# A change to a kernel

A Trainium2 kernel in Tile. Each change is traced through the code before it is run; then its result is given, and at the end why.

## The inputs

From the reference program:

~~~python
D_MODEL = 2048
BATCH = 1
SEQ = 256
DEPTH = 1
GDN_HEADS = 8
GDN_DK = 128
GDN_DV = 128
GDN_CONV = 4
GDN_CHUNK = 64
FOX_HEADS = 8
FOX_DH = 128
FOX_BLOCK = 128
MEM_LEN = 256
MEM_HEADS = 4
MEM_DH = 256
D_FF = 4 * D_MODEL
N_BRANCH = 3
EPS = 1e-6
GDN_QK = GDN_HEADS * GDN_DK
GDN_V = GDN_HEADS * GDN_DV
GDN_QKV = 2 * GDN_QK + GDN_V
FOX_W = FOX_HEADS * FOX_DH
MEM_W = MEM_HEADS * MEM_DH
IN_SPLITS = (GDN_QKV, GDN_V, GDN_HEADS, GDN_HEADS, FOX_W, FOX_W, FOX_W, FOX_HEADS, MEM_W, N_BRANCH * D_MODEL)
D_IN = 2 * GDN_QK + 2 * GDN_V + 2 * GDN_HEADS + 3 * FOX_W + FOX_HEADS + MEM_W + N_BRANCH * D_MODEL
kernel_name = "hybrid_gdn_fox_memory_block"
_drawn_inputs = setup_inputs
def setup_inputs(seed: int = 0) -> dict:
    key = jax.random.key(seed)
    ks = jax.random.split(key, 24)
    L, D = DEPTH, D_MODEL
    nrm = lambda k, shape, fan_in: jax.random.normal(k, shape, jnp.float32) * (fan_in ** -0.5)
    gain = lambda k, shape: 1.0 + 0.02 * jax.random.normal(k, shape, jnp.float32)
    a_log = jnp.log(jax.random.uniform(ks[5], (L, GDN_HEADS), jnp.float32, 1.0, 16.0))
    dt = jnp.exp(jax.random.uniform(ks[6], (L, GDN_HEADS), jnp.float32, np.log(1e-3), np.log(1e-1)))
    dt_bias = dt + jnp.log(-jnp.expm1(-dt))
    return {
        "x": jax.random.normal(ks[0], (BATCH, SEQ, D), jnp.float32),
        "mem": jax.random.normal(ks[1], (BATCH, MEM_LEN, D), jnp.float32),
        "g_mix": gain(ks[2], (L, D)),
        "w_in": nrm(ks[3], (L, D, D_IN), D),
        "conv_w": nrm(ks[4], (L, GDN_CONV, GDN_QKV), GDN_CONV),
        "a_log": a_log,
        "dt_bias": dt_bias,
        "gdn_norm_g": gain(ks[7], (L, GDN_DV)),
        "fox_b_f": jax.random.uniform(ks[8], (L, FOX_HEADS), jnp.float32, 1.0, 4.0),
        "fox_q_norm": gain(ks[9], (L, FOX_DH)),
        "fox_k_norm": gain(ks[10], (L, FOX_DH)),
        "g_mem": gain(ks[11], (L, D)),
        "w_mem_kv": nrm(ks[12], (L, D, 2 * MEM_W), D),
        "mem_q_norm": gain(ks[13], (L, MEM_DH)),
        "mem_k_norm": gain(ks[14], (L, MEM_DH)),
        "w_up_gdn": nrm(ks[15], (L, GDN_V, D), GDN_V),
        "w_up_fox": nrm(ks[16], (L, FOX_W, D), FOX_W),
        "w_up_mem": nrm(ks[17], (L, MEM_W, D), MEM_W),
        "w_out": nrm(ks[18], (L, D, D), D),
        "g_mlp": gain(ks[19], (L, D)),
        "w_ff1": nrm(ks[20], (L, D, D_FF), D),
        "w_ff2": nrm(ks[21], (L, D_FF, D), D_FF),
    }
def setup_inputs(seed=0):
    import zlib
    import numpy as np
    out = dict(_drawn_inputs(seed))
    spreads = {}
    factors = {'g_mix': 4.197,
     'gdn_norm_g': 8.0,
     'fox_q_norm': 8.0,
     'fox_k_norm': 8.0,
     'g_mem': 8.0,
     'mem_q_norm': 8.0,
     'mem_k_norm': 8.0,
     'g_mlp': 3.354}
    for name, (base, spread) in spreads.items():
        noise = np.random.default_rng([zlib.crc32(name.encode()), seed]).standard_normal(out[name].shape)
        drawn = base * np.exp(spread * noise) if base else spread * noise
        out[name] = __import__('jax').numpy.asarray(drawn.astype(out[name].dtype))
    for name, factor in factors.items():
        out[name] = (out[name] * factor).astype(out[name].dtype)
    return out
~~~

## The kernel

This version passes the check below.

~~~python
from contextlib import ExitStack
import numpy as np
import concourse.bass as bass
import concourse.tile as tile
from concourse import mybir
from concourse._compat import with_exitstack
F32 = mybir.dt.float32
F32R = mybir.dt.float32r
AF = mybir.ActivationFunctionType
ALU = mybir.AluOpType
AX = mybir.AxisListType
P = 128
D = 2048
S = 256
KT = D // P
H = 8
DFF = 4 * D
EPS = 1e-6
NEG = -1e30
C_GX, C_GM, C_GL, C_CONV = 0, 16, 32, 48
C_GDN, C_FQ, C_FK, C_MQ, C_MK, C_BIAS, C_ALOG = 144, 145, 146, 147, 149, 151, 152
NPK = 153
K_ID, K_ONE, K_GMASK, K_FMASK, K_M32, K_TBD, K_PBD, K_EV, K_OD, K_RST = (
    0, 128, 256, 640, 1024, 1152, 1156, 1160, 1161, 1162)
NCST = K_RST + 256
N4, N2, NT = 23, 6, 3
NWF, NHI, NLO = 4, 5, 5
XB = 3
PRI = 100
@with_exitstack
def body(ctx: ExitStack, tc: tile.TileContext, I, out, dbg=None):
    nc = tc.nc
    cp = ctx.enter_context(tc.tile_pool(name="cp", bufs=1))
    wp = ctx.enter_context(tc.tile_pool(name="wp", bufs=3))
    s4 = ctx.enter_context(tc.tile_pool(name="s4", bufs=N4))
    s2p = ctx.enter_context(tc.tile_pool(name="s2p", bufs=N2))
    tp = ctx.enter_context(tc.tile_pool(name="tp", bufs=2))
    sp = ctx.enter_context(tc.tile_pool(name="sp", bufs=1))
    pacc = ctx.enter_context(tc.tile_pool(name="pacc", bufs=4, space=bass.MemoryType.PSUM))
    psm = ctx.enter_context(tc.tile_pool(name="psm", bufs=4, space=bass.MemoryType.PSUM))
    dr = ctx.enter_context(tc.tile_pool(name="dr", bufs=1, space=bass.MemoryType.DRAM))
    cnt = [0]
    def nm(s):
        cnt[0] += 1
        return f"{s}{cnt[0]}"
    def t4(name, shape=(P, 4, 256), dt=F32):
        return s4.tile(list(shape), dt, tag="s4", name=nm(name))
    def t2(name, shape=(P, 2, 256), dt=F32):
        return s2p.tile(list(shape), dt, tag="s2", name=nm(name))
    class Blocks:
        def __init__(self, name, n=8, dt=F32):
            self.t = [t4(name, dt=dt) for _ in range(n // 4)]
        def __getitem__(self, k):
            if isinstance(k, slice):
                return self.t[k.start // 4][:, k.start % 4:k.start % 4 + k.stop - k.start, :]
            return self.t[k // 4][:, k % 4, :]
    class Split:
        def __init__(self, name, n=8):
            self.h, self.l = Blocks(name + "h", n, F32R), Blocks(name + "l", n, F32R)
        def __call__(self, k):
            return self.h[k], self.l[k]
    class Pairs:
        def __init__(self, name, n):
            self.t = [t4(name, (P, 2, 2, 256), F32R) for _ in range(n // 2)]
        def __call__(self, k):
            t = self.t[k // 2]
            return t[:, k % 2, 0, :], t[:, k % 2, 1, :]
        def both(self, k):
            return self.t[k // 2][:, k % 2].rearrange("p a t -> p (a t)")
    def sm():
        return psm.tile([P, 512], F32, tag="sm", name=nm("sm"))
    def acc():
        return pacc.tile([P, 512], F32, tag="acc", name=nm("acc"))
    def tap(name, ap):
        if dbg is not None and name in dbg:
            nc.sync.dma_start(dbg[name], ap)
    mm = nc.tensor.matmul
    V, A, G = nc.vector, nc.scalar, nc.gpsimd
    pk = cp.tile([P, NPK], F32, name="pk")
    cst = cp.tile([P, NCST], F32, name="cst")
    nc.sync.dma_start(pk, I["pk"])
    ident = cst[:, K_ID:K_ID + 128]
    ones = cst[:, K_ONE:K_ONE + 128]
    pwt = cp.tile([P, 4], F32, name="pwt")
    for i, e in enumerate((-0.5, 0.5, -1.0)):
        G.memset(pwt[:, i:i + 1], e)
    def power(o, a, e):
        i = {-0.5: 0, 0.5: 1, -1.0: 2}[e]
        q = o.shape[0]
        n = o.shape[1]
        G.tensor_tensor(o, a, pwt[:q, i:i + 1].to_broadcast([q, n]), ALU.pow)
    bg = []
    def spawn(gen):
        bg.append(gen)
        return gen
    def spawn_now(gen):
        next(spawn(gen))
    def tick():
        for g in list(bg):
            if next(g, 0) == 0:
                bg.remove(g)
    def finish(gen):
        while gen in bg:
            if next(gen, 0) == 0:
                bg.remove(gen)
    def wtile(n=2048):
        return wp.tile([P, n], F32, tag="wf", name=nm("wf"), bufs=NWF)
    def split_half(w, i):
        n = w.shape[1] // 2
        c = w[:, i * n:i * n + n]
        hi = wp.tile([P, n], F32R, tag="whi", name=nm("whi"), bufs=NHI)
        lo = wp.tile([P, n], F32R, tag="wlo", name=nm("wlo"), bufs=NLO)
        A.copy(hi, c)
        V.tensor_tensor(lo, c, hi.bitcast(F32), ALU.subtract)
        return hi, lo
    def weights(src, ahead=PRI):
        with tc.high_priority(ahead):
            w = wtile(src.shape[1])
            nc.sync.dma_start(w, src)
            return [split_half(w, i) for i in range(2)]
    def gemm_a(srcs, act, evac, first=None, final=False):
        ps = [acc(), acc()]
        nk = len(srcs) * 4
        for c, src in enumerate(srcs):
            parts = weights(src) if first is None else first[c]
            order = [(k4, tb) for k4 in range(4) for tb in range(2)]
            if final and c == len(srcs) - 1:
                order.sort(key=lambda o: o[1])
            for k4, tb in order:
                k = c * 4 + k4
                xh, xl = act(k)
                wh, wl = (t[:, k4 % 2 * 512:k4 % 2 * 512 + 512] for t in parts[k4 // 2])
                t = slice(tb * 128, tb * 128 + 128)
                mm(ps[tb], xh[:, t], wh, start=(k == 0), stop=False)
                mm(ps[tb], xh[:, t], wl, start=False, stop=False)
                mm(ps[tb], xl[:, t], wh, start=False, stop=(k == nk - 1))
                if final and k == nk - 1:
                    evac(tb, ps[tb])
            tick()
        for tb in range(2):
            if not final:
                with tc.high_priority(PRI + 50):
                    evac(tb, ps[tb])
    def mm3(o, wh, wl, xh, xl, first, last):
        mm(o, wh, xh, start=first, stop=False)
        mm(o, wl, xh, start=False, stop=False)
        mm(o, wh, xl, start=False, stop=last)
    def gemm_b(srcs, act, dst):
        t = t2("lo")
        for f, src in enumerate(srcs):
            ps = acc()
            parts = weights(src)
            for k in range(KT):
                wh, wl = (t_[:, k % 8 * 128:k % 8 * 128 + 128] for t_ in parts[k // 8])
                ops = [(ps, wh, act.both(k)), (ps[:, 0:256], wl, act(k)[0])]
                if k == KT - 1:
                    ops.reverse()
                for i, (o, w, x) in enumerate(ops):
                    mm(o, w, x, start=(k == 0 and i == 0), stop=(k == KT - 1 and i == 1))
            tick()
            A.copy(t[:, f, :], ps[:, 256:512])
            V.tensor_tensor(dst[:, f, :], ps[:, 0:256], t[:, f, :], ALU.add)
    def gemm_b2(srcs, act, dst):
        t = t2("lo")
        ps = [acc(), acc()]
        with tc.high_priority(PRI):
            w = [wtile(src.shape[1]) for src in srcs]
            for w_, src in zip(w, srcs):
                nc.sync.dma_start(w_, src)
            halves = [[split_half(w_, i) for w_ in w] for i in range(2)]
        for k in range(KT):
            ops = []
            for f in range(2):
                wh, wl = (t_[:, k % 8 * 128:k % 8 * 128 + 128] for t_ in halves[k // 8][f])
                ops.append((f, ps[f], wh, act.both(k)))
                ops.append((f, ps[f][:, 0:256], wl, act(k)[0]))
            ops = ops[0::2] + ops[1::2] if k < KT - 1 else ops[1::2] + ops[0::2]
            for i, (f, o, w_, x) in enumerate(ops):
                mm(o, w_, x, start=(k == 0 and i < 2), stop=(k == KT - 1 and i >= 2))
            if k % 8 == 7:
                tick()
        for f in range(2):
            A.copy(t[:, f, :], ps[f][:, 256:512])
            V.tensor_tensor(dst[:, f, :], ps[f][:, 0:256], t[:, f, :], ALU.add)
    def turned(src, n=4):
        a = s2p.tile([P, 4, n, 32], F32, tag="turn", name=nm("ta"), bufs=NT)
        V.transpose(a, src.rearrange("p (c i b) -> p b c i", b=4, i=32))
        d = dr.tile([P, 4, n * 32], F32, tag=f"turn{n}", bufs=4, name=nm("turn"))
        nc.sync.dma_start(d, a.rearrange("p b c r -> p b (c r)"))
        b = s2p.tile([P, 4, n * 32], F32, tag="turn", name=nm("tb"), bufs=NT)
        nc.sync.dma_start(b, d.rearrange("(a q) b x -> (q b) a x", a=4))
        return b.rearrange("p a (c r) -> p c a r", c=n)
    def in_32(ap):
        return ap.rearrange("p c (a r) -> p c a r", a=4)
    def load_T(src, q):
        xt = t4("xt")
        nc.sync.dma_start(xt, src[:, q * 4:q * 4 + 4, :])
        return xt
    def split_scaled(dst, xt, q, gcol, rows=None, ks=range(4)):
        for k in ks:
            g = pk[:, gcol + q * 4 + k:gcol + q * 4 + k + 1]
            h, l = dst(q * 4 + k)
            if rows is None:
                A.activation(h, xt[:, k, :], AF.Copy, scale=g)
                V.scalar_tensor_tensor(l, xt[:, k, :], g, h.bitcast(F32), ALU.mult, ALU.subtract)
            else:
                V.scalar_tensor_tensor(xt[:, k, :], xt[:, k, :], g, rows, ALU.mult, ALU.mult)
                A.copy(h, xt[:, k, :])
                V.tensor_tensor(l, xt[:, k, :], h.bitcast(F32), ALU.subtract)
    def row_stats(name, src):
        ss = sp.tile([P, 2, 2], F32, name=nm(name))
        for tb in range(2):
            for i in range(2):
                xt = t4("xs", (P, 1024))
                nc.sync.dma_start(xt, src[tb][:, i * 1024:i * 1024 + 1024])
                A.activation(xt, xt, AF.Square, accum_out=ss[:, tb, i:i + 1])
            yield 1
        st = sp.tile([P, 2], F32, name=nm(name))
        V.tensor_reduce(st, ss, AX.X, ALU.add)
        V.tensor_scalar(st, st, 1.0 / D, EPS, ALU.mult, ALU.add)
        power(rstd[name], st, -0.5)
        yield 1
    rstd = {n: sp.tile([P, 2], F32, name="rstd_" + n) for n in ("m", "x")}
    rstd_m, rstd_x = rstd["m"], rstd["x"]
    rbc = cp.tile([P, 256], F32, name="rbc")
    mact, hact = Split("m", 16), Pairs("h", 16)
    xt0, w0 = t4("xt"), wtile()
    first = [[]]
    for i in range(2):
        nc.sync.dma_start(xt0[:, 2 * i:2 * i + 2, :], I["memT"][:, 2 * i:2 * i + 2, :])
        nc.sync.dma_start(w0[:, i * 1024:i * 1024 + 1024], I["w_kv"][0, 0][:, i * 1024:i * 1024 + 1024])
    for i in range(2):
        split_scaled(mact, xt0, 0, C_GM, ks=(2 * i, 2 * i + 1))
        first[0].append(split_half(w0, i))
    for q in range(1, 4):
        split_scaled(mact, load_T(I["memT"], q), q, C_GM)
        first.append(weights(I["w_kv"][0, q], 0))
    def prep_x():
        nc.sync.dma_start(cst, I["cst"])
        yield 1
        for _ in row_stats("m", I["mem"]):
            yield 1
        for _ in row_stats("x", I["x"]):
            yield 1
        pr = sm()
        for tb in range(2):
            dg = tp.tile([P, 128], F32, tag="dg", name=nm("dg"), bufs=1)
            V.tensor_scalar(dg, ident, rstd_x[:, tb:tb + 1], None, ALU.mult)
            mm(pr[:, tb * 128:tb * 128 + 128], ones, dg, start=True, stop=True)
        A.copy(rbc, pr[:, :256])
        yield 1
        for q in range(4):
            xt = load_T(I["xT"], q)
            for i in range(2):
                split_scaled(hact, xt, q, C_GX, rbc, ks=(2 * i, 2 * i + 1))
                yield 1
    gq = cp.tile([P, 3], F32, name="gq")
    V.tensor_scalar(gq[:, 0:1], pk[:, C_FQ:C_FQ + 1], 128 ** -0.5, None, ALU.mult)
    V.tensor_scalar(gq[:, 1:3], pk[:, C_MQ:C_MQ + 2], 256 ** -0.5, None, ALU.mult)
    def head_scale(ps, rs, nh, dh, f2):
        sc = {} if rs is None else {"scale": rs}
        f = tp.tile([P, 4], F32, tag="hnf", name=nm("hnf"), bufs=4)
        sq = t2("sq", (P, 512))
        if nh == 2:
            for h in range(2):
                A.activation(sq[:, h * dh:h * dh + dh], ps[:, h * dh:h * dh + dh], AF.Square, **sc,
                             accum_out=f[:, h:h + 1])
        else:
            A.activation(sq, ps, AF.Square, **sc)
            V.tensor_reduce(f[:, :nh], sq.rearrange("p (h d) -> p h d", h=nh), AX.X, ALU.add)
        V.tensor_scalar(f[:, :nh], f[:, :nh], 1.0 / dh, EPS, ALU.mult, ALU.add)
        power(f2, f[:, :nh], -0.5)
        if rs is not None:
            V.tensor_scalar(f2, f2, rs, None, ALU.mult)
    def heads_T(n, dst, tb, gains):
        pt = turned(n)
        yield 1
        yield 1
        ng = len(gains)
        for gi, g in enumerate(gains):
            A.activation(in_32(dst[:, gi:4:ng, tb * 128:tb * 128 + 128]), pt[:, gi:4:ng], AF.Copy, scale=g)
    def key_T(ps, rs, nh, dh, dst, tb, gains):
        f2 = tp.tile([P, 4], F32, tag="hnf2", name=nm("hnf2"), bufs=4)[:, :nh]
        head_scale(ps, rs, nh, dh, f2)
        n = t2("hn", (P, 512))
        V.tensor_tensor(n.rearrange("p (h d) -> p h d", h=nh), ps.rearrange("p (h d) -> p h d", h=nh),
                        f2.unsqueeze(2).to_broadcast([P, nh, dh]), ALU.mult)
        yield 1
        yield from heads_T(n, dst, tb, gains)
    def query_T(ps, rs, nh, dh, dst, tb, gains, f2):
        head_scale(ps, rs, nh, dh, f2)
        yield from heads_T(ps, dst, tb, gains)
    def split(o_h, o_l, ps):
        A.copy(o_h, ps)
        V.tensor_tensor(o_l, ps, o_h.bitcast(F32), ALU.subtract)
    kTm = [t4("kTm") for _ in range(2)]
    vm = [t4("vm", (P, 2, 512)) for _ in range(2)]
    bg_prep = spawn(prep_x())
    for g in range(2):
        def ev(tb, ps, g=g):
            spawn_now(key_T(ps, rstd_m[:, tb:tb + 1], 2, 256, kTm[g], tb,
                            [pk[:, C_MK + i:C_MK + i + 1] for i in range(2)]))
        gemm_a([I["w_kv"][g, c] for c in range(4)], mact, ev, first if g == 0 else None)
    for g in range(2):
        def ev(tb, ps, g=g):
            A.activation(vm[g][:, tb, :], ps, AF.Copy, scale=rstd_m[:, tb:tb + 1])
        gemm_a([I["w_kv"][2 + g, c] for c in range(4)], mact, ev)
    finish(bg_prep)
    qTm = [t4("qTm") for _ in range(2)]
    fqm = sp.tile([P, 2, 4], F32, name="fqm")
    oM = Split("oM")
    def mem_attn(h):
        pl = sm()
        for tb in range(2):
            for d in range(2):
                c = h % 2 * 2 + d
                mm(pl[:, tb * 256:tb * 256 + 256], qTm[h // 2][:, c, tb * 128:tb * 128 + 128],
                   kTm[h // 2][:, c, :], start=(d == 0), stop=(d == 1))
        L = t2("Lm", (P, 2, 2, 128))
        small = lambda n: tp.tile([P, 2], F32, tag=n, name=nm(n))
        mx, sv, rs = small("mmx"), small("msv"), small("mrs")
        V.tensor_reduce(mx, pl.rearrange("p (b k) -> p b k", b=2), AX.X, ALU.max, negate=True)
        V.tensor_tensor(mx, mx, fqm[:, :, h], ALU.mult)
        for tb in range(2):
            c = slice(tb * 256, tb * 256 + 256)
            A.activation(L[:, :, tb, :], pl[:, c].rearrange("p (b k) -> p b k", b=2), AF.Exp,
                         bias=mx[:, tb:tb + 1], scale=fqm[:, tb, h:h + 1], accum_out=sv[:, tb:tb + 1])
        V.reciprocal(rs, sv)
        for tb in range(2):
            V.tensor_scalar(L[:, :, tb, :], L[:, :, tb, :], rs[:, tb:tb + 1], None, ALU.mult)
        yield 1
        pt = turned(L.rearrange("p b c k -> p (b c k)"))
        yield 1
        yield 1
        pT = t2("pTm", (P, 512))
        A.copy(in_32(pT.rearrange("p (c t) -> p c t", c=4)), pt)
        yield 1
        po = sm()
        for d in range(2):
            for kb in range(2):
                w = h % 2 * 256 + d * 128
                mm(po[:, d * 256:d * 256 + 256], vm[h // 2][:, kb, w:w + 128],
                   pT[:, kb * 256:kb * 256 + 256], start=(kb == 0), stop=(kb == 1))
        split(oM.h[2 * h:2 * h + 2], oM.l[2 * h:2 * h + 2], po.rearrange("p (a t) -> p a t", a=2))
    def mem_heads():
        for h in range(4):
            for _ in mem_attn(h):
                yield 1
            yield 1
    NR = 96
    E = []
    colb = sp.tile([P, 2, 8], F32, name="colb")
    colc = sp.tile([P, 2, 8], F32, name="colc")
    colt = sp.tile([P, 8, 6], F32, name="colt")
    d_row = dr.tile([16, 256], F32, name="d_row")
    def head_scalars():
        pssm = sm()
        wsm = weights(I["w_small"])
        for k in range(KT):
            wh, wl = (t[:, k % 8 * NR:k % 8 * NR + NR] for t in wsm[k // 8])
            mm3(pssm[:NR, :256], wh, wl, *hact(k), k == 0, k == KT - 1)
        rows = [t4("rows", (NR, 4, 256)) for _ in range(2)]
        t_, e_, u_, w_ = (rows[0][:, i, :] for i in range(4))
        r_, mn, bc = (rows[1][:, i, :] for i in range(3))
        beta, cum = bc[0:32], bc
        V.memset(bc[32:64], 0.0)
        V.tensor_scalar(t_, pssm[:NR, :256], pk[:NR, C_BIAS:C_BIAS + 1], None, ALU.add)
        A.activation(e_, t_, AF.Abs)
        A.activation(e_, e_, AF.Exp, scale=-1.0)
        V.tensor_scalar(u_, e_, 1.0, None, ALU.add)
        V.reciprocal(r_, u_)
        V.scalar_tensor_tensor(w_, u_, -1.0, e_, ALU.add, ALU.subtract)
        V.tensor_tensor(w_, w_, r_, ALU.mult)
        A.activation(e_, u_, AF.Ln)
        V.tensor_tensor(w_, e_, w_, ALU.subtract)
        V.tensor_scalar(mn, t_, 0.0, None, ALU.min)
        A.activation(beta, mn[0:32, :], AF.Exp)
        V.tensor_tensor(beta, beta, r_[0:32, :], ALU.mult)
        V.tensor_tensor(mn[64:96, :], mn[64:96, :], w_[64:96, :], ALU.subtract)
        V.tensor_tensor_scan(cum[64:96, :], ones[64:96, 0:1].to_broadcast([32, 256]), mn[64:96, :], 0.0,
                             ALU.mult, ALU.add)
        ea = sp.tile([64, 1], F32, name="ea")
        A.activation(ea[32:64, :], pk[32:64, C_ALOG:C_ALOG + 1], AF.Exp)
        V.tensor_scalar(t_[32:64, :], t_[32:64, :], 0.0, None, ALU.max)
        V.tensor_tensor(w_[32:64, :], w_[32:64, :], t_[32:64, :], ALU.add)
        V.tensor_scalar(w_[32:64, :], w_[32:64, :], ea[32:64, :], -1.0, ALU.mult, ALU.mult)
        gam = t2("gam", (64, 4, 64))
        gam_f = gam.rearrange("p c t -> p (c t)")
        V.tensor_tensor_scan(gam_f[32:64, :], cst[32:64, K_RST:K_RST + 256], w_[32:64, :], 0.0, ALU.mult, ALU.add)
        yield 1
        g_ = gam[32:64]
        gt = sp.tile([64, 4, 1], F32, name="gt")
        V.tensor_copy(gt[32:64], gam[32:64, :, 63:64])
        ct = t4("ct", (64, 4, 4, 64))
        V.memset(ct[32:64], 0.0)
        for c in range(4):
            V.tensor_scalar(ct[32:64, c, c, :], g_[:, c, :], -1.0, None, ALU.mult)
            if c < 3:
                V.tensor_scalar(ct[32:64, c + 1, c, :], g_[:, c, :], -1.0, gt[32:64, c, :], ALU.mult, ALU.add)
        for d in (2, 3):
            for c in range(4 - d):
                V.tensor_scalar(ct[32:64, c + d, c, :], ct[32:64, c + d - 1, c, :], gt[32:64, c + d - 1, :], None,
                                ALU.add)
        ct_f = ct.rearrange("p a c t -> p a (c t)")
        nc.sync.dma_start(d_row[0:8, :], gam_f[32:40, :])
        nc.sync.dma_start(d_row[8:16, :], cum[64:72, :])
        yield 1
        pcol, pct = sm(), sm()
        for tb in range(2):
            nc.tensor.transpose(pcol[:, tb * NR:tb * NR + NR], bc[:, tb * 128:tb * 128 + 128], ident[0:NR, 0:NR])
        for i, (tb, c) in enumerate(((0, 0), (0, 1), (0, 2), (0, 3), (1, 2), (1, 3))):
            nc.tensor.transpose(pct[:, i * 8:i * 8 + 8], ct_f[32:40, c, tb * 128:tb * 128 + 128],
                                ident[32:40, 32:40])
        pc2 = pcol[:, 0:2 * NR].rearrange("p (b r) -> p b r", b=2)
        V.tensor_copy(colb, pc2[:, :, 0:8])
        V.tensor_copy(colc, pc2[:, :, 64:72])
        V.tensor_copy(colt.rearrange("p h s -> p s h"), pct[:, 0:48].rearrange("p (s h) -> p s h", s=6))
    def decay(hf):
        mk = cst[:, K_GMASK:K_GMASK + 384]
        gb = t4("gb")
        nc.sync.dma_start(gb, d_row[hf * 4:hf * 4 + 4, :].partition_broadcast(P))
        e = (t4("Ea", (P, 4, 4, 64)), t2("Eb", (P, 4, 2, 64)))
        yield 1
        for b, (s0, s1) in enumerate(((0, 4), (4, 6))):
            n = (s1 - s0) * 64
            V.tensor_tensor(e[b].rearrange("p h s t -> p h (s t)"), gb[:, :, 256 - n:256],
                            mk[:, s0 * 64:s1 * 64].unsqueeze(1).to_broadcast([P, 4, n]), ALU.add)
            V.tensor_tensor(e[b], e[b], colt[:, hf * 4:hf * 4 + 4, s0:s1].unsqueeze(3).to_broadcast(
                [P, 4, s1 - s0, 64]), ALU.add)
            yield 1
        for b in range(2):
            A.activation(e[b], e[b], AF.Exp)
        E.append([t.rearrange("p h s t -> p h (s t)") for t in e])
    oA = []
    o_tok = [None, None]
    zt = []
    def conv_pair(xp, ft0, dst, then):
        y = t2("cy")
        for f in range(2):
            cw = lambda i: pk[:, C_CONV + (ft0 + f) * 4 + i:C_CONV + (ft0 + f) * 4 + i + 1]
            A.activation(y[:, f, :], xp[:, f, 1:257], AF.Copy, scale=cw(0))
            for i in range(1, 4):
                V.scalar_tensor_tensor(y[:, f, :], xp[:, f, 1 + i:257 + i], cw(i), y[:, f, :], ALU.mult, ALU.add)
        yield 1
        A.activation(dst, y, AF.Silu)
        for _ in then():
            yield 1
    def gdn_gemm(hf):
        kT, qT = t4("kT"), t4("qT")
        vt = t4("vt", (P, 2, 4, 128))
        sums = tp.tile([P, 2, 2, 4], F32, tag="sums", name=nm("sums"))
        nk = tp.tile([P, 2, 4], F32, tag="nk", name=nm("nk"))
        sc = tp.tile([P, 2, 4], F32, tag="sc", name=nm("sc"))
        rq = tp.tile([P, 2, 4], F32, tag="rq", name=nm("rq"))
        flat = lambda t: t.rearrange("p b h -> p (b h)")
        st = dict(kT=kT, qT=qT, vt=vt, rq=rq, sc=sc)
        def squares(w, pr_):
            def then():
                d = (kT, qT)[w][:, pr_ * 2:pr_ * 2 + 2, :]
                sq = t2("ksq")
                A.activation(sq, d, AF.Square)
                yield 1
                pss = sm()
                for f in range(2):
                    for tb in range(2):
                        mm(pss[:, tb * 2 + f:tb * 2 + f + 1], sq[:, f, tb * 128:tb * 128 + 128], ones[:, 0:1],
                           start=True, stop=True)
                V.tensor_scalar(sums[:, w, :, pr_ * 2:pr_ * 2 + 2],
                                pss[:, 0:4].rearrange("p (b f) -> p b f", b=2), EPS, None, ALU.add)
                if pr_ == 1 and w == 0:
                    power(flat(nk), flat(sums[:, 0]), 0.5)
                    power(flat(sc), flat(sums[:, 0]), -1.0)
                    V.tensor_tensor(sc, sc, colb[:, :, hf * 4:hf * 4 + 4], ALU.mult)
                if pr_ == 1 and w == 1:
                    power(flat(rq), flat(sums[:, 1]), -0.5)
                    V.tensor_scalar(rq, rq, 128 ** -0.5, None, ALU.mult)
            return then
        def values(vT, pr_):
            def then():
                pv = turned(vT.rearrange("p f t -> p (f t)"))
                yield 1
                yield 1
                for f in range(2):
                    for tb in range(2):
                        h = pr_ * 2 + f
                        V.tensor_scalar(vt[:, tb, h, :].rearrange("p (a r) -> p a r", a=4), pv[:, f * 2 + tb],
                                        nk[:, tb, h:h + 1], None, ALU.mult)
            return then
        last = None
        for w, base in ((0, 8), (1, 0), (2, 16)):
            for pr_ in range(2):
                ft0 = base + hf * 4 + pr_ * 2
                xp = tp.tile([P, 2, 260], F32, tag="xp", name=nm("xp"), bufs=2)
                V.memset(xp[:, :, 0:4], 0.0)
                gemm_b([I["w_qkv"][ft0], I["w_qkv"][ft0 + 1]], hact, xp[:, :, 4:260])
                if w < 2:
                    dst, then = (kT, qT)[w][:, pr_ * 2:pr_ * 2 + 2, :], squares(w, pr_)
                else:
                    vT = t2("vT")
                    dst, then = vT, values(vT, pr_)
                last = spawn(conv_pair(xp, ft0, dst, then))
        return st, last
    NB, NU = 8, 32
    def gdn_chain(hf, st):
        kT, qT, vt, rq, sc = (st[n] for n in ("kT", "qT", "vt", "rq", "sc"))
        Eh = E[hf]
        Mt = (t4("Mta"), t2("Mtb", (P, 4, 128)))
        At = (t4("Ata"), t2("Atb", (P, 4, 128)))
        def products(dst, rhs, heads):
            for h in heads:
                p = sm()
                mm(p[:, 0:256], kT[:, h, 0:128], rhs[:, h, :], start=True, stop=True)
                mm(p[:, 256:384], kT[:, h, 128:256], rhs[:, h, 128:256], start=True, stop=True)
                for tb, (a0, a1) in enumerate(((0, 256), (256, 384))):
                    V.scalar_tensor_tensor(dst[tb][:, h, :], p[:, a0:a1], sc[:, tb, h:h + 1], Eh[tb][:, h, :],
                                           ALU.mult, ALU.mult)
        for hs in ((0, 1), (2, 3)):
            products(Mt, kT, hs)
            yield 1
        dM = dr.tile([2, 4, P, 32], F32, tag="dM", bufs=2, name=nm("dM"))
        for b in range(4):
            q = slice(b * 32, b * 32 + 32)
            for tb in range(2):
                nc.sync.dma_start(dM[tb, :, q, :].rearrange("h j i -> j h i"), Mt[tb][q, :, q])
        Mu = t4("Mu", (NU, 32, 32))
        nc.sync.dma_start(Mu, dM.rearrange("t h (b j) i -> (t h b) j i", b=4))
        X = t4("X", (NU, 32, 32))
        G.memset(X, 0.0)
        G.memset(X.rearrange("p a b -> p (a b)")[:, 0:1024:33], 1.0)
        for hs in ((0, 1), (2, 3)):
            products(At, qT, hs)
            yield 1
        for j in range(31):
            n = 31 - j
            t = tp.tile([NU, 256], F32, tag="Xt", name=nm("Xt"), bufs=1)[:, 0:n * (j + 1)].rearrange(
                "p (i c) -> p i c", i=n)
            V.tensor_tensor(t, Mu[:, j, j + 1:32].unsqueeze(2).to_broadcast([NU, n, j + 1]),
                            X[:, j:j + 1, 0:j + 1].to_broadcast([NU, n, j + 1]), ALU.mult)
            V.tensor_tensor(X[:, j + 1:32, 0:j + 1], X[:, j + 1:32, 0:j + 1], t, ALU.subtract)
            if j % XB == XB - 1:
                yield 1
        dX = dr.tile([NU, 1024], F32, tag="dX", bufs=2, name=nm("dX"))
        nc.sync.dma_start(dX, X.rearrange("p i c -> p (i c)"))
        Tc, TTc = (t2(n, (P, NB, 32)) for n in ("Tc", "TTc"))
        nc.sync.dma_start(Tc, dX.rearrange("(u b) (i c) -> (b i) u c", b=4, c=32))
        Ms = t4("Ms", (P, 2, 4, 128))
        for tb in range(2):
            G.tensor_tensor(Ms[:, tb], Mt[tb][:, :, 0:128],
                            cst[:, K_M32:K_M32 + 128].unsqueeze(1).to_broadcast([P, 4, 128]), ALU.mult)
        yield 1
        V.transpose(TTc.rearrange("p u c -> p (u c)"), Tc.rearrange("p u c -> p (u c)"))
        TTbd = t4("TTbd", (P, NB, 4, 32))
        V.tensor_tensor(TTbd, TTc.unsqueeze(2).to_broadcast([P, NB, 4, 32]),
                        cst[:, K_TBD:K_TBD + 4].unsqueeze(1).unsqueeze(3).to_broadcast([P, NB, 4, 32]), ALU.mult)
        yield 1
        p1 = sm()
        for u in range(NB):
            mm(p1[:, u * 32:u * 32 + 32], Ms[:, u // 4, u % 4, :], Tc[:, u, :], start=True, stop=True)
        Pc = t2("Pc", (P, NB, 32))
        A.copy(Pc, p1[:, 0:256].rearrange("p (u c) -> p u c", u=NB))
        Pbd = t4("Pbd", (P, NB, 4, 32))
        V.tensor_tensor(Pbd, Pc.unsqueeze(2).to_broadcast([P, NB, 4, 32]),
                        cst[:, K_PBD:K_PBD + 4].unsqueeze(1).unsqueeze(3).to_broadcast([P, NB, 4, 32]), ALU.mult)
        yield 1
        p2 = sm()
        for u in range(NB):
            mm(p2[:, u * 32:u * 32 + 32], Pbd[:, u].rearrange("p a c -> p (a c)"), TTc[:, u, :], start=True, stop=True)
        TT = t4("TT", (P, NB, 4, 32))
        p2v = p2[:, 0:256].rearrange("p (u c) -> p u c", u=NB)
        for hv in range(2):
            q = slice(hv * 64, hv * 64 + 64)
            G.memset(TT[q, :, 2 - 2 * hv:4 - 2 * hv, :], 0.0)
            V.tensor_scalar(TT[q, :, 2 * hv, :], TTc[q], cst[q, K_EV:K_EV + 1], None, ALU.mult)
            V.scalar_tensor_tensor(TT[q, :, 2 * hv + 1, :], TTc[q], cst[q, K_OD:K_OD + 1], p2v[q],
                                   ALU.mult, ALU.subtract)
        TTf = TT.rearrange("p u a c -> p u (a c)")
        yield 1
        hc = lambda h: slice(h * 128, h * 128 + 128)
        v4 = lambda p: p.rearrange("p (h d) -> p h d", h=4)
        us = []
        for tb in range(2):
            vb = vt[:, tb]
            if tb == 1:
                pm = sm()
                for h in range(4):
                    mm(pm[:, hc(h)], Mt[0][:, h, 128:256], us[0][:, h, :], start=True, stop=True)
                V.tensor_tensor(vb, vb, v4(pm), ALU.subtract)
                yield 1
            pa = sm()
            for h in range(4):
                mm(pa[0:64, hc(h)], TTf[0:64, tb * 4 + h, 0:64], vb[0:64, h, :], start=True, stop=True)
            ua = t2("ua", (P, 4, 128))
            A.copy(ua[0:64], v4(pa)[0:64])
            yield 1
            pb = sm()
            for h in range(4):
                mm(pb[:, hc(h)], Mt[tb][0:64, h, 0:128], ua[0:64, h, :], start=True, stop=True)
            V.tensor_tensor(vb[64:128], vb[64:128], v4(pb)[64:128], ALU.subtract)
            yield 1
            pu = sm()
            for h in range(4):
                mm(pu[:, hc(h)], TTf[:, tb * 4 + h, :], vb[:, h, :], start=True, stop=True)
            u = t2("u", (P, 4, 128))
            A.copy(u, v4(pu))
            us.append(u)
            yield 1
        u0, u1 = us
        o = t4("o_tok", (P, 2, 4, 128))
        oss = tp.tile([P, 2, 4], F32, tag="oss", name=nm("oss"))
        junk = tp.tile([P, 128], F32, tag="oj", name=nm("oj"), bufs=1)
        p9s = []
        for tb in range(2):
            p9 = sm()
            for h in range(4):
                mm(p9[:, hc(h)], At[0][:, h, tb * 128:tb * 128 + 128], u0[:, h, :], start=True, stop=(tb == 0))
                if tb == 1:
                    mm(p9[:, hc(h)], At[1][:, h, :], u1[:, h, :], start=False, stop=True)
            p9s.append(p9)
            for h in range(4):
                A.activation(junk, p9[:, hc(h)], AF.Square, scale=rq[:, tb, h:h + 1], accum_out=oss[:, tb, h:h + 1])
        V.tensor_scalar(oss, oss, 1.0 / 128, EPS, ALU.mult, ALU.add)
        fr = tp.tile([P, 2, 4], F32, tag="fr", name=nm("fr"))
        power(fr.rearrange("p b h -> p (b h)"), oss.rearrange("p b h -> p (b h)"), -0.5)
        V.tensor_tensor(fr, fr, rq, ALU.mult)
        yield 1
        for tb in range(2):
            V.tensor_tensor(o[:, tb], v4(p9s[tb]), fr[:, tb, :].unsqueeze(2).to_broadcast([P, 4, 128]), ALU.mult)
        while len(zt) <= hf:
            yield 1
        V.tensor_tensor(o, o, zt[hf].rearrange("p b (h d) -> p b h d", h=4), ALU.mult)
        yield 1
        while len(oA) <= hf:
            oA.append(Split("oA", 4))
        pts = [turned(o[:, tb].rearrange("p h d -> p (h d)")) for tb in range(2)]
        yield 1
        yield 1
        for tb in range(2):
            t = slice(tb * 128, tb * 128 + 128)
            oh, ol = (in_32(x.t[0][:, :, t]) for x in (oA[hf].h, oA[hf].l))
            gcol = pk[:, C_GDN:C_GDN + 1]
            A.activation(oh, pts[tb], AF.Copy, scale=gcol)
            for c in range(4):
                V.scalar_tensor_tensor(ol[:, c], pts[tb][:, c], gcol, oh[:, c].bitcast(F32), ALU.mult, ALU.subtract)
            yield 1
    oB = []
    FS = ((0, 128), (128, 384))
    def fox_gemm(g):
        qT, kT, v = t4("qTf"), t4("kTf"), t4("vf", (P, 2, 512))
        fq = tp.tile([P, 2, 4], F32, tag="fqf", name=nm("fqf"))
        def ev_q(tb, ps):
            spawn_now(query_T(ps, None, 4, 128, qT, tb, [gq[:, 0:1]], fq[:, tb, :]))
        def ev_k(tb, ps):
            spawn_now(key_T(ps, None, 4, 128, kT, tb, [pk[:, C_FK:C_FK + 1]]))
        def ev_v(tb, ps):
            A.copy(v[:, tb, :], ps)
        for i, ev in enumerate((ev_q, ev_k, ev_v)):
            gemm_a([I["w_fox"][2 * i + g, c] for c in range(4)], hact, ev)
        return qT, kT, v, fq
    def fox_attn(g, qT, kT, v, fq):
        oB.append(Split("oB", 4))
        cum_bc = t4("cum_bc")
        nc.sync.dma_start(cum_bc, d_row[8 + g * 4:12 + g * 4, :].partition_broadcast(P))
        fmask = cst[:, K_FMASK:K_FMASK + 384]
        yield 1
        for hp_ in range(2):
            L = tp.tile([P, 2, 384], F32, tag="Lf", name=nm("Lf"), bufs=2)
            for f in range(2):
                h = hp_ * 2 + f
                pl = sm()
                mm(pl[:, 0:128], qT[:, h, 0:128], kT[:, h, 0:128], start=True, stop=True)
                mm(pl[:, 128:384], qT[:, h, 128:256], kT[:, h, :], start=True, stop=True)
                for tb, (a0, a1) in enumerate(FS):
                    c = g * 4 + h
                    V.scalar_tensor_tensor(L[:, f, a0:a1], fmask[:, a0:a1], colc[:, tb, c:c + 1],
                                           cum_bc[:, h, 0:a1 - a0], ALU.add, ALU.subtract)
                    V.scalar_tensor_tensor(L[:, f, a0:a1], pl[:, a0:a1], fq[:, tb, h:h + 1], L[:, f, a0:a1],
                                           ALU.mult, ALU.add)
            yield 1
            small = lambda n: tp.tile([P, 2, 2], F32, tag=n, name=nm(n))
            mx, sv, rs = small("fmx"), small("fsv"), small("frs")
            for b, (a0, a1) in enumerate(FS):
                V.tensor_reduce(mx[:, :, b:b + 1], L[:, :, a0:a1], AX.X, ALU.max, negate=True)
            for f in range(2):
                for b, (a0, a1) in enumerate(FS):
                    A.activation(L[:, f, a0:a1], L[:, f, a0:a1], AF.Exp, bias=mx[:, f, b:b + 1],
                                 accum_out=sv[:, f, b:b + 1])
            V.reciprocal(rs, sv)
            for f in range(2):
                for b, (a0, a1) in enumerate(FS):
                    V.tensor_scalar(L[:, f, a0:a1], L[:, f, a0:a1], rs[:, f, b:b + 1], None, ALU.mult)
            yield 1
            pts = [turned(L[:, f, :], 3) for f in range(2)]
            yield 1
            yield 1
            pTs = []
            for f in range(2):
                pT = t2("pTf", (P, 384))
                A.copy(in_32(pT.rearrange("p (c t) -> p c t", c=3)), pts[f])
                pTs.append(pT)
            yield 1
            po = sm()
            for f in range(2):
                h = hp_ * 2 + f
                mm(po[:, f * 256:f * 256 + 256], v[:, 0, h * 128:h * 128 + 128], pTs[f][:, 0:256],
                   start=True, stop=False)
                mm(po[:, f * 256 + 128:f * 256 + 256], v[:, 1, h * 128:h * 128 + 128], pTs[f][:, 256:384],
                   start=False, stop=True)
            hs = slice(hp_ * 2, hp_ * 2 + 2)
            split(oB[g].h[hs], oB[g].l[hs], po.rearrange("p (a t) -> p a t", a=2))
            yield 1
    y, yT = [], []
    def tok_tiles(name):
        t = [[t4(name, (P, 1024)) for _ in range(2)] for _ in range(2)]
        return lambda tb, g: t[tb][g // 2][:, g % 2 * 512:g % 2 * 512 + 512]
    def gate(br, g, dst):
        def ev(tb, ps):
            A.activation(dst(tb), ps, AF.Sigmoid)
        gemm_a([I["w_gate"][br * 4 + g, c] for c in range(4)], hact, ev)
    def y_T(tb, g):
        pt = turned(y[0](tb, g))
        yield 1
        yield 1
        t = slice(tb * 128, tb * 128 + 128)
        split(in_32(yT[0].h.t[g][:, :, t]), in_32(yT[0].l.t[g][:, :, t]), pt)
        yield 1
    def up(br, g, act, gt, last=False):
        def ev(tb, ps):
            ys = y[0](tb, g)
            if gt is None:
                V.tensor_tensor(ys, ps, ys, ALU.mult)
                return
            V.tensor_tensor(gt[tb], ps, gt[tb], ALU.mult)
            V.tensor_tensor(ys, ys, gt[tb], ALU.add)
            if last:
                spawn_now(y_T(tb, g))
        gemm_a([I["w_up"][br, g, c] for c in range(2)], act, ev)
    def combine(br, act, last):
        for g in range(4):
            gt = [tp.tile([P, 512], F32, tag="gt", name=nm("gt"), bufs=2) for _ in range(2)]
            gate(br, g, lambda tb: gt[tb])
            up(br, g, act, gt, last)
    for g in range(2):
        def ev(tb, ps, g=g):
            spawn_now(query_T(ps, None, 2, 256, qTm[g], tb, [gq[:, 1 + i:2 + i] for i in range(2)],
                              fqm[:, tb, 2 * g:2 * g + 2]))
        gemm_a([I["w_mq"][g, c] for c in range(4)], hact, ev)
    hs_gen = spawn(head_scalars())
    next(hs_gen)
    spawn(mem_heads())
    def decays():
        while hs_gen in bg:
            yield 1
        for hf in range(2):
            for _ in decay(hf):
                yield 1
    dec = spawn(decays())
    st0, last0 = gdn_gemm(0)
    def chain_after(hf, st, last):
        while last in bg or len(E) <= hf:
            yield 1
        for _ in gdn_chain(hf, st):
            yield 1
    c0 = spawn(chain_after(0, st0, last0))
    st1, last1 = gdn_gemm(1)
    c1 = spawn(chain_after(1, st1, last1))
    for g in range(2):
        ztile = t4("zt", (P, 2, 512))
        def ev(tb, ps, ztile=ztile):
            A.activation(ztile[:, tb, :], ps, AF.Silu)
        gemm_a([I["w_z"][g, c] for c in range(4)], hact, ev)
        zt.append(ztile)
    f0 = fox_gemm(0)
    a0 = spawn(fox_attn(0, *f0))
    y.append(tok_tiles("y"))
    for g in range(4):
        gate(0, g, lambda tb: y[0](tb, g))
    finish(c0)
    finish(c1)
    for g in range(4):
        up(0, g, lambda k: oA[k // 4](k % 4), None)
    f1 = fox_gemm(1)
    a1 = spawn(fox_attn(1, *f1))
    combine(2, oM, False)
    finish(a0)
    finish(a1)
    yT.append(Split("y", 16))
    combine(1, lambda k: oB[k // 4](k % 4), True)
    xcol = tok_tiles("x2")
    for tb in range(2):
        for i in range(4):
            nc.sync.dma_start(xcol(tb, i), I["x"][tb][:, i * 512:i * 512 + 512])
    s2 = sp.tile([P, 2, 4], F32, name="s2")
    h2 = Pairs("h2", 16)
    def x2_T(tb, g):
        xs = xcol(tb, g)
        if g < 3:
            pt = turned(xs)
            yield 1
            yield 1
            pts = [pt[:, c] for c in range(4)]
            wide = lambda ap: ap.rearrange("p (a r) -> p a r", a=4)
        else:
            pt = sm()
            for c in range(4):
                nc.tensor.transpose(pt[:, c * 128:c * 128 + 128], xs[:, c * 128:c * 128 + 128], ident)
            pts = [pt[:, c * 128:c * 128 + 128] for c in range(4)]
            wide = lambda ap: ap
        for c in range(4):
            k = g * 4 + c
            t = slice(tb * 128, tb * 128 + 128)
            gc = pk[:, C_GL + k:C_GL + k + 1]
            o_h, o_l = (wide(b_[:, t]) for b_ in h2(k))
            A.activation(o_h, pts[c], AF.Copy, scale=gc)
            V.scalar_tensor_tensor(o_l, pts[c], gc, o_h.bitcast(F32), ALU.mult, ALU.subtract)
        junk = t2("sq", (P, 512))
        A.activation(junk, xs, AF.Square, accum_out=s2[:, tb, g:g + 1])
        yield 1
    for g in range(4):
        def ev(tb, ps, g=g):
            xs = xcol(tb, g)
            V.tensor_tensor(xs, xs, ps, ALU.add)
            (spawn_now if g < 3 else spawn)(x2_T(tb, g))
        gemm_a([I["w_out"][g, c] for c in range(4)], yT[0], ev)
    tick()
    s2s = sp.tile([P, 2], F32, name="s2s")
    V.tensor_reduce(s2s, s2, AX.X, ALU.add)
    V.tensor_scalar(s2s, s2s, 1.0 / D, EPS, ALU.mult, ALU.add)
    r2 = sp.tile([P, 2], F32, name="r2")
    V.reciprocal(r2, s2s)
    for q in range(4):
        u = Split("u", 16)
        for fp in range(8):
            r = t2("fr")
            gemm_b2([I["w_ff1"][q * 16 + fp * 2 + i] for i in range(2)], h2, r)
            A.activation(r, r, AF.Relu)
            V.tensor_tensor(r, r, r, ALU.mult)
            sl = slice(fp * 2, fp * 2 + 2)
            split(u.h[sl], u.l[sl], r)
        for g in range(4):
            def ev(tb, ps, g=g):
                xs = xcol(tb, g)
                n = 256 if q == 3 and g == 3 else 512
                for i in range(0, 512, n):
                    V.scalar_tensor_tensor(xs[:, i:i + n], ps[:, i:i + n], r2[:, tb:tb + 1], xs[:, i:i + n],
                                           ALU.mult, ALU.add)
                    if q == 3:
                        nc.sync.dma_start(out[tb * 128:tb * 128 + 128, g * 512 + i:g * 512 + i + n], xs[:, i:i + n])
            gemm_a([I["w_ff2"][g, q * 4 + c] for c in range(4)], u, ev, final=(q == 3 and g == 3))
def constants():
    c = np.zeros((P, NCST), np.float32)
    p = np.arange(P)
    c[:, K_ID:K_ID + 128] = np.eye(P)
    c[:, K_ONE:K_ONE + 128] = 1.0
    i = np.arange(256)
    c[:, K_GMASK:K_GMASK + 256] = np.where(p[:, None] > i[None, :], NEG, 0.0)
    c[:, K_GMASK + 256:K_GMASK + 384] = np.where(p[:, None] > i[None, :128], NEG, 0.0)
    c[:, K_FMASK:K_FMASK + 128] = np.where(i[None, :128] > p[:, None], NEG, 0.0)
    c[:, K_FMASK + 128:K_FMASK + 384] = np.where(i[None, :] > p[:, None] + 128, NEG, 0.0)
    jb, ib = p[:, None] // 32, np.arange(128)[None, :] // 32
    c[:, K_M32:K_M32 + 128] = (jb % 2 == 0) & (ib == jb + 1)
    b4 = np.arange(4)[None, :]
    c[:, K_TBD:K_TBD + 4] = b4 == jb
    c[:, K_PBD:K_PBD + 4] = (jb % 2 == 1) & (b4 == jb - 1)
    c[:, K_EV] = p // 32 % 2 == 0
    c[:, K_OD] = p // 32 % 2 == 1
    c[:, K_RST:K_RST + 256] = i[None, :] % 64 != 0
    return c
def prep(inp):
    f = {k: np.asarray(v) for k, v in inp.items()}
    w = f["w_in"][0]
    def blk_a(w):
        K, N = w.shape
        return np.ascontiguousarray(
            w.reshape(K // 512, 4, 128, N // 512, 512).transpose(3, 0, 2, 1, 4)).reshape(N // 512, K // 512, P, 2048)
    def blk_b(w):
        K, N = w.shape
        return np.ascontiguousarray(
            w.reshape(K // 128, 128, N // 128, 128).transpose(2, 1, 0, 3)).reshape(N // 128, P, K)
    def xT(x):
        return np.ascontiguousarray(x.reshape(256, 16, 128).transpose(2, 1, 0))
    x, mem = f["x"][0], f["mem"][0]
    sm = np.zeros((D, 96), np.float32)
    sm[:, 0:8] = w[:, 4096:4104]
    sm[:, 32:40] = w[:, 4104:4112]
    sm[:, 64:72] = w[:, 7184:7192]
    pk = np.zeros((P, NPK), np.float32)
    col = lambda v: v.reshape(-1, P).T
    pk[:, C_GX:C_GX + 16] = col(f["g_mix"][0])
    pk[:, C_GM:C_GM + 16] = col(f["g_mem"][0])
    pk[:, C_GL:C_GL + 16] = col(f["g_mlp"][0])
    pk[:, C_CONV:C_CONV + 96] = f["conv_w"][0].reshape(4, 24, P).transpose(2, 1, 0).reshape(P, 96)
    pk[:, C_GDN:C_GDN + 1] = col(f["gdn_norm_g"][0])
    pk[:, C_FQ:C_FQ + 1] = col(f["fox_q_norm"][0])
    pk[:, C_FK:C_FK + 1] = col(f["fox_k_norm"][0])
    pk[:, C_MQ:C_MQ + 2] = col(f["mem_q_norm"][0])
    pk[:, C_MK:C_MK + 2] = col(f["mem_k_norm"][0])
    pk[32:40, C_BIAS] = f["dt_bias"][0]
    pk[64:72, C_BIAS] = f["fox_b_f"][0]
    pk[32:40, C_ALOG] = f["a_log"][0]
    return {
        "x": np.ascontiguousarray(x.reshape(2, P, D)),
        "mem": np.ascontiguousarray(mem.reshape(2, P, D)),
        "xT": xT(x), "memT": xT(mem),
        "pk": pk, "cst": constants(),
        "w_small": np.ascontiguousarray(sm.reshape(16, P, 96).transpose(1, 0, 2)).reshape(P, 16 * 96),
        "w_qkv": blk_b(w[:, 0:3072]),
        "w_z": blk_a(w[:, 3072:4096]),
        "w_fox": blk_a(w[:, 4112:7184]),
        "w_mq": blk_a(w[:, 7192:8216]),
        "w_gate": blk_a(w[:, 8216:14360]),
        "w_kv": blk_a(f["w_mem_kv"][0]),
        "w_up": np.stack([blk_a(f[n][0]) for n in ("w_up_gdn", "w_up_fox", "w_up_mem")]),
        "w_out": blk_a(f["w_out"][0]),
        "w_ff1": blk_b(f["w_ff1"][0]),
        "w_ff2": blk_a(f["w_ff2"][0]),
    }
def kernel(**inputs):
    import concourse.bacc as bacc
    from concourse.bass_utils import run_bass_kernel_spmd
    arrays = prep(inputs)
    nc = bacc.Bacc("TRN2", target_bir_lowering=False, num_devices=1)
    aps = {k: nc.dram_tensor(k, v.shape, F32, kind="ExternalInput").ap() for k, v in arrays.items()}
    out = nc.dram_tensor("out", (S, D), F32, kind="ExternalOutput").ap()
    with tile.TileContext(nc) as tc:
        body(tc, aps, out)
    r = run_bass_kernel_spmd(nc, [arrays], core_ids=[0])
    return r.results[0]["out"].reshape(1, S, D)
~~~

## The check

Each version is built for the chip and then run in the instruction-level simulator with its race detector on. The run must end, and the outputs must be finite and agree with the reference within bounds. A version can fail by a data race, a semaphore race, a deadlock, NaN or inf, wrong values, a read of memory that it has not written, or a refusal by the build. The simulator fills memory that was never written with NaN and refuses most reads of bytes that still belong to an earlier tile. Tile gives a tile its slot at its first write; tiles of one tag take their slots in the order in which the code first writes them, while other ready work may be reordered; a deadlock over slots is found when the kernel is built. The race detector takes semaphore waits and drains, with what follows from them, as order. Queue order serves between TensorE's matmuls and transposes, except in the row-tile case below; on another engine it does not order a compute instruction's write after an earlier compute instruction's read, whatever the distance. It also counts as data races, when nothing orders them, two engines on one PSUM bank and 32-partition quadrant, reads included; two matmuls from different row tiles of one tiling mode into one bank and quadrant; and two Pool instructions in which different Q7 cores both read or both write the same 16 partitions, the cores being counted from each operand's start partition. A wait on an engine's compute instruction covers its earlier compute instructions. Most reads of SBUF or PSUM bytes last written under another tensor's name are refused, padding included.

## Change 1, to the kernel above

~~~diff
--- before.py
+++ after.py
@@ -25,7 +25,7 @@
 NCST = K_RST + 256
 N4, N2, NT = 23, 6, 3
 NWF, NHI, NLO = 4, 5, 5
-XB = 3
+XB = 2
 PRI = 100
 @with_exitstack
 def body(ctx: ExitStack, tc: tile.TileContext, I, out, dbg=None):
@@ -773,14 +773,13 @@
     a0 = spawn(fox_attn(0, *f0))
     y.append(tok_tiles("y"))
     for g in range(4):
-        gate(0, g, lambda tb: y[0](tb, g))
+        gate(2, g, lambda tb: y[0](tb, g))
+        up(2, g, oM, None)
+    f1 = fox_gemm(1)
+    a1 = spawn(fox_attn(1, *f1))
     finish(c0)
     finish(c1)
-    for g in range(4):
-        up(0, g, lambda k: oA[k // 4](k % 4), None)
-    f1 = fox_gemm(1)
-    a1 = spawn(fox_attn(1, *f1))
-    combine(2, oM, False)
+    combine(0, lambda k: oA[k // 4](k % 4), False)
     finish(a0)
     finish(a1)
     yT.append(Split("y", 16))
~~~

### Trace

1. Hunks.
- `XB = 3` to `2`: the elimination loop of `gdn_chain` yields more often. This changes trace order only.
- The first `y` writer becomes `gate(2, g)` with `up(2, g, oM, None)`. `fox_gemm(1)` and `a1` move before `finish(c0)`. Branch 0 goes through `combine`. Affected tags include s4 (23 slots), s2 (6), turn (3), sm (4), acc (4), gt, fqf and Lf.

2. Values. `y = sigmoid(gate2) * up2`, then branches 0 and 1 are added through `gt`. The indices `w_gate[br*4+g]` and `w_up[br, g]` use the same `br`. `oM` is finished within the gdn ticks. `oA[0]` and `oA[1]` are read after both `finish` calls, and c0 appends its entry first. `len(oA) <= hf` fills both entries.

3. Tick timeline. `gemm_a` gives one tick per source and `gemm_b` one per source.
- `gdn_gemm(0)` takes T1–12 and `gdn_gemm(1)` takes T13–24.
- z takes T25–32 and fox0 takes T33–44.
- After the change, gate and up take T45–68 (6 ticks per g) and fox1 takes T69–80.
- Before the change, the gates took T45–60, followed by the finishes.

4. Chain length. There are 4 product yields, then the elimination yields: j%2==1 for j in 0..30 gives 15 (10 with XB=3). Then come 4 yields (Ms, TTbd, Pbd, TT), 3+4 solve yields, 1 after `fr`, 1 after z, 2 after `turned` and 2 final. The total is 36 (31 before).
- `last0` needs about 4 ticks, so c0 starts near T17 and ends near T53 (before: T48).
- c1 starts near T29 and ends near T65 (before: T60).
- Both end inside the gate/up section, so the finishes are no-ops.

5. a0 is spawned at T44 and has 1+2×6 yields, so it ends near T58. a1 therefore does not overlap it on the two `Lf` or `fqf` slots.

6. Does s4 exceed 23 live tiles? The long-lived tiles are `hact` (8) and `oM` (4). `oM` is now read until T68; before, it was read even later. `oA` is now held through fox1 instead of being freed before it.
- During fox1: hact 8, y 4, oA 4, oB0 2, qTf/kTf/vf 3 gives 21. `oM` is freed at T68.
- a1 first advances in `combine(0)`: cum_bc 1 and oB1 2 are added. oB1 is first written by `split` at the end of hp_=0.
- At that point: hact 8, y 4, oA 4, oB0 2, q/k/v 3, cum_bc 1 gives 22, and oB1 h and l give 24.

7. Is any of those 22 already released at that write?
- The a1 steps are: tick 1 DMA of `cum_bc`, tick 2 logits for hp0, tick 3 softmax, tick 4 `turned`, tick 5 idle, tick 6 pT copies, tick 7 `po` and `split(oB[1].h[0:2], ...)`.
- qTf, kTf and cum_bc are read again at tick 8 (hp1 logits). vf is read at tick 13.
- `oA` is read until `up(0, 3)`, tick 24 of the combine. hact and oB0 are read in `combine(1)`, and y later still.
- So 24 tiles are live in trace order.

8. The passing code at the same point held `oM` (4) in place of `oA` (4) during `combine(2, oM)` with a1 running, which gives the same 24 against `N4 = 23`. The excess has to be resolved by reordering.
- The hp1 logits depend only on qTf, kTf, cum_bc, an sm slot and the second `Lf` slot (bufs=2). They can run before oB1.l gets its slot, and they free three s4 tiles.
- For sm, `po` holds one of 4 slots while the two `pl` tiles use others. Gemms use acc.
- The 24 therefore resolves in both versions, and the new count is identical.

9. Window T45–65. The base is hact 8 and oM 4, giving 12.
- Old y writes: two tiles at T48 (g=0, tb 0 and 1) and two at T56 (g=2).
- New y writes: T48 and T60, so the second pair comes later.
- New T49: 12, y 2, fox0 3 with cum_bc 1, giving 18. zt1 makes 19.
- c0 at step ~32 has `o_tok` (1), with At, vt and TT just released. oA0 (2) is written near T52.
- c1 at step ~20–27 holds Mta, Ata, vt and up to Ms, TTbd or Pbd, TT, about 5–6.
- T49: about 19+1+5 = 25 by this rough count. T51–52: 12+2+4(→1 after the hp1 logits)+oB0 2+zt1 1+c0 2–3+c1 5 gives 25–26.
- Old version at T47–49: 12 + y 2 + fox 4 + zt1 1 + oA0 2 + c1 (step 18–20, the TT stage, with Mt, At, vt and two more, 5) gives 26. `TTbd` is written but never read, so it frees at once, which removes one from each count.
- Both versions exceed 23 in trace order. The printed lines do not fix how far reordering absorbs this.

10. What differs is that c1's dense stage (Ms, Pbd, TT) now falls near T49–52. That coincides with the first oB0 write (T51), the oA0 write and a still-live `o_tok`. Earlier, T33–44 has both chains holding Mta, Ata, vt, Mu and X for five ticks longer. At T36–37, c0 and c1 are both near the elimination stage: 12 + zt 2 + c0 5–6 + c1 5 gives about 24–25. First writes keep their order within a tag, so a blocked write can hold back the writes whose readers would free slots.

11. Tile orders the conflicting accesses to its tiles, so here no race, stale read or new operand arises. The only live risk is an s4, s2 or turn slot cycle under the shifted interleaving, which would be found at build. The peaks match those of the passing code within counting error, and chain work can run ahead to free slots. A pass is slightly more likely than a deadlock. The riskiest new write is oB0 at T51, and it is relieved by the hp1 logits freeing qTf, kTf and cum_bc.

Verdict before the run: it passes the check (chance of passing: 52 in 100).

### Result

The version deadlocked.

~~~text
DeadlockException: Deadlock detected!
Tile TT843_4341 (needed by I-4342, InstMemset from kernel.py::572) is waiting for a slot of tag 's4' of pool 's4' (bufs=23); all of that tag's slots are held by Ata572_3103, Mta570_3101, h10_100, h11_101, h12_102, h13_103, h14_104, h15_105, h16_106, h9_99, kTf619_3333, oAh812_4213, oAl813_4214, oMh162_886, oMh163_887, oMl164_888, oMl165_889, qTf618_3332, vf620_3334, vt387_2104, y760_3976, y762_3978, zt576_3117.
Tile acc955_4939 (needed by I-4951, InstMatmult from kernel.py::134) is waiting for a slot of tag 'acc' of pool 'pacc' (bufs=4); all of that tag's slots are held by acc904_4662, acc905_4663, acc943_4862, acc944_4863.
Tile whi970_5020 (needed by I-5022, InstTensorCopy from kernel.py::113) is waiting for a slot of tag 'whi' of pool 'wp' (bufs=5); all of that tag's slots are held by whi958_4943, whi960_4947, whi963_4982, whi965_4986, whi968_5016.
Tile wf995_5162 (needed by I-5163, InstDMACopy from kernel.py::119) is waiting for a slot of tag 'wf' of pool 'wp' (bufs=4); all of that tag's slots are held by wf967_5014, wf972_5048, wf979_5086, wf984_5120.
If the tiles on a line above must be live at the same time, raise bufs= for their tag or give some of them another tag.
  line 923, in kernel: with tile.TileContext(nc) as tc:
~~~

## Trying a fix

The first line says that `TT843` waits for `s4` while 23 tiles hold it: hact 8, oM 4, fox0's q/k/v 3, y 2, oA0 2, and c1's `Mta`, `Ata`, `vt` plus `zt576`. oM is freed only by `up(2, 3)`, but the third gate must first write the other y pair, queued behind `TT` in `s4`; the held `acc` pairs fit that. `qTf` and `kTf` need the hp1 logits, whose `pl` tiles likely stand behind c1's `pa` in tag `sm`, and `pa` reads `TT`. `XB = 2` raises the elimination yields from 10 to 15 per chain, moving c1's `TT` about five ticks later, onto fox0 and oA0. A repair can place `TT` before that crowding. Restoring `XB` does so for both chains; a 24th slot of 4 KiB would overfill nearly full SBUF.

~~~diff
--- before.py
+++ after.py
@@ -26,5 +26,5 @@
 N4, N2, NT = 23, 6, 3
 NWF, NHI, NLO = 4, 5, 5
-XB = 2
+XB = 3
 PRI = 100
 @with_exitstack
~~~

With `XB = 3` the background steps up to T60 fall on the same ticks as in the passing kernel, and the second y pair is first written at T60 instead of T56, so `s4` is no fuller there. Afterwards 22 tiles stay live until oM goes at T68. The oB1 write still reaches 24, but no chain then blocks the hp1 logits that free three tiles. The remaining risk is a changed scheduling order. Chance of passing: 88 in 100.

The patched version passed the check.

The pass confirms that `XB = 3` cures this deadlock for the check; the link through tag `sm` was not tested alone, and the patched version was not run on a chip. In the cause, "onto fox0 and oA0" is wrong: `TT` met both already at T45, and the delay put it behind `cum_bc` and the first `y` pair. The finer elimination yields are given up; the new branch order stays.

## Why change 1 failed

The deciding rule, from the check's description, is that tiles of one tag are first written in code order. Before the change, c0 started at T16 and c1 at T28, and `TT`, step 18 of a chain, fell at T45. That was before `cum_bc` and the first `y` pair, so 21 live tiles plus `TT` fitted the 23 slots. The patched version has the same order there.

On a chip. The build stops while the instructions are being ordered, so no program exists and nothing reaches a chip.

The trace in hindsight. Step 9 holds that "Both versions exceed 23 in trace order", but a total of live tiles does not tell which write must wait. It took T47–49 for the old `TT` stage. In fact old `TT` was first written at T45, so it already held its slot when the first `y` pair asked for slots; in the failing version it asked after them. Step 11 then took equal peaks for equal risk.

Step 4 started the chains one tick late: `last0` leaves `bg` at T16 and c0 begins in the same tick, so the starts are T16 and T28. In the failing version oA0 is written at T50, not "near T52".

Step 11 relied on "the hp1 logits freeing qTf, kTf and cum_bc". Step 8 had checked only for a free `sm` slot, not for write order within the tag. Placing `pa = sm()` at T51, ahead of a0's `po` and `pl`, would have shown those tiles likely queued behind a reader of `TT`. Of the three, only `cum_bc` is absent from the message's holders. Step 11 also called oB0 at T51 the riskiest new write, but the write that blocked was `TT` at T50.

To carry over. When a change alters the yield count of interleaved generators in a Tile kernel, place each first write of the tight tag on its exact tick and count the holders there. Do not count a holder as freeable if its last reader waits, directly or through other work, for the blocked tile, for a later tile of its tag, or for a tile of another tag that comes there after one whose first write waits for the blocked tile.
